# A change to a kernel

A Trainium2 kernel in Tile. Each change is traced through the code before it is run; then its result is given, and at the end why.

## The inputs

From the reference program:

~~~python
D_MODEL = 1024
BATCH = 1
SEQ = 256
DEPTH = 2
EPS = 1e-6
GLA_HEADS = 4
GLA_DK = 128
GLA_DV = 256
GLA_GATE_RANK = 16
GLA_GATE_TAU = 16.0
GLA_CHUNK = 64
GLA_PROJ = GLA_HEADS * (2 * GLA_DK + 2 * GLA_DV) + GLA_GATE_RANK
SWA_HEADS = 16
SWA_KV_HEADS = 4
SWA_GROUP = SWA_HEADS // SWA_KV_HEADS
SWA_HEAD_DIM = 64
SWA_WINDOW = 128
SWA_BLOCK = 128
ROT_DIM = SWA_HEAD_DIM // 4
ROPE_THETA = 500000.0
PEER_HEADS = 8
PEER_N_KEYS = 128
PEER_EXPERTS = PEER_N_KEYS * PEER_N_KEYS
PEER_TOPK = 16
PEER_QDIM = 256
PEER_BLOCK = 128
CHUNK = 64
Q_BLOCK = 128
D_FF = 4 * D_MODEL
A_HEADS = 4
A_DQK = 128
A_DV = D_MODEL // A_HEADS
B_HEADS = 8
B_NOPE = 128
B_ROPE = 64
B_VDIM = D_MODEL // B_HEADS
B_QLORA = 384
B_KVLORA = 256
ROPE_THETA_2 = 10000.0
N_A = DEPTH // 2
N_B = DEPTH - N_A
A_PROJ = A_HEADS * (2 * A_DQK + A_DV) + D_MODEL + 2 * A_HEADS
_drawn_inputs = setup_inputs
def setup_inputs(seed=0):
    out = dict(first_inputs(seed))
    for name, value in second_inputs(seed + 1).items():
        if name != "x":
            out[name + "_2"] = value
    return out
def setup_inputs(seed=0):
    import zlib
    import numpy as np
    out = dict(_drawn_inputs(seed))
    spreads = {}
    factors = {'norm_g': 3.314,
     'gla_b_g2': 4.359,
     'gla_norm_g': 7.062,
     'kv_mod_b': 6.407,
     'kv_norm_g': 8.0,
     'swa_sinks': 8.0,
     'mod_b_2': 2.682,
     'norm_g_2': 3.094,
     'a_head_norm_2': 8.0,
     'b_q_norm_2': 8.0,
     'kv_mod_b_2': 8.0,
     'kv_norm_2': 8.0,
     'kv_lora_norm_2': 8.0}
    for name, (base, spread) in spreads.items():
        noise = np.random.default_rng([zlib.crc32(name.encode()), seed]).standard_normal(out[name].shape)
        drawn = base * np.exp(spread * noise) if base else spread * noise
        out[name] = __import__('jax').numpy.asarray(drawn.astype(out[name].dtype))
    for name, factor in factors.items():
        out[name] = (out[name] * factor).astype(out[name].dtype)
    return out
~~~

## The kernel

This version passes the check below. Parts that the changes do not touch are left out, as marked.

~~~python
from collections import deque
from contextlib import ExitStack
import numpy as np
import concourse.bass as bass
import concourse.tile as tile
from concourse import act_sets, mybir
from concourse._compat import with_exitstack
F32 = mybir.dt.float32
F32R = mybir.dt.float32r
I32 = mybir.dt.int32
U32 = mybir.dt.uint32
AF = mybir.ActivationFunctionType
ALU = mybir.AluOpType
X = mybir.AxisListType.X
PSUM = bass.MemoryType.PSUM
TABLES = {n: i for i, n in enumerate(act_sets.set_names())}
T = 256
D = 1024
KD = D // 128
# ... lines 20 to 41 left out
):
    _cst(_n, _k)
def _constants():
    p = np.arange(128)
    f = np.arange(128)
    out = {}
    out["ident"] = np.eye(128)
    out["iota"] = np.tile(f, (128, 1))
    def rot(head, half):
        r = np.zeros((128, 128))
        for h in range(0, 128, head):
            for d in range(half):
                r[h + d, h + d + half] = -1.0
                r[h + d + half, h + d] = 1.0
        return r.T
    out["rot1"] = rot(64, 8)
    out["rot2"] = rot(64, 32)
    out["cmask"] = (p[:, None] <= f[None, :]) & (p[:, None] // 64 == f[None, :] // 64)
    swa = np.full((128, 384), NEG)
    swa[:, :128][p[:, None] >= f[None, :]] = 0.0
    m = np.arange(256)
    rel = p[:, None] + 128 - m[None, :]
    swa[:, 128:][(rel >= 0) & (rel < 128)] = 0.0
    out["swa"] = swa
    mla = np.full((128, 384), NEG)
    mla[:, :128][p[:, None] // 64 >= f[None, :] // 64] = 0.0
    mla[:, 128:][(128 + p[:, None]) // 64 >= m[None, :] // 64] = 0.0
    out["mla"] = mla
    sel = np.zeros((128, 4, 128))
    for h in range(4):
        sel[32 * h, h, :] = 1.0
    out["sel"] = sel.reshape(128, 512)
    return np.concatenate([out[n] for n in CONST if n != "_n"], 1).astype(np.float32)
def _inv_freqs():
    f = np.float32
    i1 = f(500000.0) ** (-np.arange(0, 16, 2, dtype=f) / f(16))
    i2 = f(10000.0) ** (-np.arange(0, 64, 2, dtype=f) / f(64))
    c1 = np.zeros(128, f)
    c2 = np.zeros(128, f)
    for h in range(0, 128, 64):
        c1[h:h + 8] = i1
        c1[h + 8:h + 16] = i1
        c2[h:h + 32] = i2
        c2[h + 32:h + 64] = i2
    return c1, c2
def _om(w):
    k, n = w.shape
    w = w.reshape(k // 128, 128, n // 128, 128)
    return [w[:, :, j].transpose(1, 0, 2).reshape(128, k) for j in range(n // 128)]
def _kom(w):
    k, n = w.shape
    b = w.reshape(k // 128, 128, n // 128, 128).transpose(1, 0, 2, 3).reshape(128, -1)
    return [b[:, i:i + 1024] for i in range(0, b.shape[1], 1024)]
def _km(w):
    return [w[k:k + 128] for k in range(0, w.shape[0], 128)]
def _pad(w, n):
    return np.concatenate([w, np.zeros((w.shape[0], n - w.shape[1]), w.dtype)], 1)
def _weight_chunks(a):
    c = []
    def zipped(*lists):
        return [x for group in zip(*lists) for x in group]
    w = a["gla_w_in"][0]
    c += zipped(_km(w[:, 2048:3072]), _km(w[:, 1024:2048]))
    c += _om(_pad(w[:, 3072:3088], 128))
    c += zipped(_om(w[:, 512:1024]), _om(w[:, :512]))
    c += _km(a["gla_w_out"][0])
    def peer(l):
        q = a["peer_w_q"][l]
        r = _kom(q[:, :384]) + _kom(q[:, 384:896]) + _om(q[:, 896:])
        u = a["peer_u"][l].reshape(128, 128, 8, 128)
        v = a["peer_v"][l].reshape(128, 128, 1024)
        r += [u[:, j].transpose(2, 1, 0).reshape(128, 1024) for j in range(128)]
        r += [v[:, j] for j in range(128)]
        return r
    c += peer(0)
    kv = a["kv_w"]
    c += _kom(kv)
    heads = []
    for j in range(8):
        lo = 8 * (j // 4) + j % 4
# ... lines 122 to 128 stand in the diff
        w1 = a["ffn_w1_2"][l]
        r = _kom(w1[:, :128 * GROUP])
        w1 = _om(w1)
        w2 = _km(a["ffn_w2_2"][l])
        r += w1[GROUP:LEAD]
        for j in range(32):
            r += w1[j + LEAD:j + LEAD + 1] + [w2[j]]
        return r
    w = a["a_w_in_2"][0]
    kq = [x for h in range(0, 512, 128) for x in (w[:, 512 + h:640 + h], w[:, h:h + 128])]
    c += _kom(np.concatenate([np.repeat(w[:, 3072:3080], 32, axis=1)] + kq[:2], 1))
    c += _km(w[:, 1024:2048])
    c += [x for m in kq[2:] for x in _om(m)]
    og = w[:, 2048:3072].reshape(4, 2, 128, 2, 512).transpose(3, 0, 2, 1, 4)
    c += [og[e, i].reshape(128, 1024) for e in range(2) for i in range(4)]
    c += _km(a["a_w_out_2"][0])
    c += ffn(0)
    wd = a["w_dkv_2"]
    c += _kom(np.concatenate([wd, wd[:, 256:320]], 1))
    c += _kom(a["b_w_qa_2"][0])
    wu = a["w_ukv_2"].reshape(256, 8, 256)
    kn = _om(wu[:, :, :128].reshape(256, 1024))
    c += [np.concatenate(kn[4 * i:4 * i + 4], 1) for i in range(2)]
    c += _km(wu[:, :, 128:].reshape(256, 1024))
    wb = a["b_w_qb_2"][0].reshape(384, 8, 192)
    for j in range(4):
        rope = np.concatenate([wb[:, 2 * j, 128:], wb[:, 2 * j + 1, 128:]], 1)
        c.append(np.concatenate(_om(rope) + _om(wb[:, 2 * j, :128]), 1))
        c += _om(wb[:, 2 * j + 1, :128])
    c += _km(a["b_w_o_2"][0])
    c += ffn(1)
    return c
def _widths():
    full = 1024
    w = [full] * (1 + 4 + 4 + 8 + 8 + 8)
    w += [full] * (16 + 128 + 128)
    w += [full] * (2 + 2 + 8 + 8)
    w += [full] * (16 + 128 + 128)
    w += [full] * (2 + 4 + 4 + 8 + 8 + 8 + 64)
    w += [full] * (3 + 3 + 2 + 2)
    w += [768, 384] * 4
    w += [full] * (8 + 64)
    return w
WIDTHS = _widths()
MOD_ORDER = []
def _mods(base, parts):
    for q in parts:
        MOD_ORDER.extend(range(base + 8 * q, base + 8 * q + 8))
for _k in range(8):
    MOD_ORDER.extend((8 + _k, _k))
_mods(0, (2, 4, 3, 5))
_mods(96, (1, 0))
_mods(48, (1, 0, 2, 4, 3, 5))
_mods(112, (1, 0, 2, 4, 3, 5))
_mods(208, (1, 0))
_mods(160, (1, 0, 2, 4, 3, 5))
def _mod_tiles(a):
    def rows(w):
        return w.T.reshape(-1, 128, D)
    every = [rows(a["mod_w"][0]), rows(a["mod_w"][1]), rows(a["kv_mod_w"]),
             rows(a["mod_w_2"][0]), rows(a["mod_w_2"][1]), rows(a["kv_mod_w_2"])]
    out = np.empty((224, 128, D), np.float32)
    starts = (0, 48, 96, 112, 160, 208)
    where = {n: i for i, n in enumerate(MOD_ORDER)}
    for s, r in zip(starts, every):
        for i in range(r.shape[0]):
            out[where[s + i]] = r[i]
    return out
def _columns(a):
    def col(v):
        return np.asarray(v).reshape(-1, 128).T
    i1, i2 = _inv_freqs()
    g = a["a_b_gates_2"][0]
    parts = {
        "modb": np.concatenate([col(a["mod_b"]), col(a["kv_mod_b"]), col(a["mod_b_2"]),
                                col(a["kv_mod_b_2"])], 1),
        "norm_g": col(a["norm_g"]), "kv_norm_g": col(a["kv_norm_g"]),
        "final_g": col(a["final_norm_g"]), "norm_g2": col(a["norm_g_2"]),
        "kv_norm2": col(a["kv_norm_2"]), "b_g2": col(a["gla_b_g2"]),
        "b_q_norm": col(a["b_q_norm_2"]), "kv_lora": col(a["kv_lora_norm_2"]),
# ... lines 209 to 214 left out
class Stream:
    RAW, HI, LO = 3, 3, 3
    def __init__(self, k, dram):
        self.k, self.nc, self.dram = k, k.nc, dram
        self.off = [0]
        for w in WIDTHS:
            self.off.append(self.off[-1] + 128 * w)
# ... lines 222 to 250 left out
    def next(self, budget=1400, prepare=True):
        i = self.at
        if prepare:
            self.prepare()
            self.k.pump(budget)
        self.at += 1
        return self.hi.pop(i), self.lo.pop(i)
class Region:
    def __init__(self, ap):
        self.ap, self.at, self.tags = ap, 0, {}
    def tile(self, shape, dtype, name=None, tag=None, bufs=1):
        n = int(np.prod(shape[1:]))
        key = tag or name
        if key not in self.tags:
            self.tags[key] = ([self.cut(n) for _ in range(bufs)], [0])
        tiles, at = self.tags[key]
        at[0] += 1
        t = tiles[at[0] % bufs]
        return t if dtype == F32 else t.bitcast(dtype)
# ... lines 270 to 273 left out
class Stats:
    def __init__(self, k, pool, dim, n, dst=None, tag=""):
        self.k, self.pool, self.dim, self.n, self.dst, self.tag = k, pool, dim, n, dst, tag
        self.seen, self.squares, self.ready, self.first = 0, deque(), deque(), True
        self.ss = k.pw([128, T])
    def add(self, src, scale=1.0):
        q = self.pool.tile([128, T], F32, name="sq", tag="sq" + self.tag, bufs=6)
        self.k.nc.scalar.activation(q, src, AF.Square, scale=scale)
        self.squares.append((self.seen, q))
        self.seen += 1
    def pairs(self, lag=0):
        while self.squares and self.squares[0][0] + lag < self.seen:
# ... lines 286 to 294 left out
            self.ready.append((i, q))
# ... lines 296 to 314 left out
class Fold:
    def __init__(self, k, pool, a, b, squares=None, name="xa", second=None, prep=()):
        self.k, self.a, self.second, self.prep = k, a, second, prep
# ... lines 318 to 321 left out
        if second is not None:
            self.stats.append(Stats(k, squares, D, KD, tag="2"))
# ... lines 324 to 329 left out
    def tile(self, d):
        nc, k = self.k.nc, self.k
        hi, lo = (t[:, d, :T] for t in self.x)
        a = self.a[:, d:d + 1]
        nc.scalar.activation(hi, k.x[:, d], AF.Copy, scale=a)
        for i, st in enumerate(self.stats):
            st.add(k.x[:, d], self.second[:, d:d + 1] if i else 1.0)
        self.end()
        self.late = lambda: nc.vector.scalar_tensor_tensor(lo, k.x[:, d], a, hi.bitcast(F32), op0=ALU.mult,
                                                           op1=ALU.subtract)
        if d % 2:
            for st in self.stats:
                st.pairs(2)
        k.prepare(self.prep, d)
# ... lines 344 to 358 left out
class Kernel:
    def __init__(self, ctx, tc, ins, out, dump=None, stop=None):
# ... lines 361 to 364 left out
        self.live = []
        self.later = ExitStack()
        self.dump_to, self.stop = dump or {}, stop
    def pump(self, budget):
        self.credit = min(self.credit + budget, 2 * budget)
        while self.credit > 0 and self.bg:
            cost = next(self.bg[0], None)
# ... lines 372 to 377 left out
        if self.mod_gen is not None:
            self.mod_due += self.mod_rate
            while self.mod_due >= 1 and self.mod_gen is not None:
                self.mod_due -= 1
                if next(self.mod_gen, None) is None:
# ... lines 383 to 385 left out
    def finish_mods(self):
        for _ in self.mod_gen or ():
            pass
        self.mod_gen = None
    def finish(self, gen):
        while gen in self.bg:
            for _ in self.bg[0]:
# ... lines 393 to 405 left out
    def pw(self, shape):
        return self.psum.tile(shape, F32, name="w", tag="w", bufs=4)
    def pacc(self):
        return [self.psum.tile([128, 512], F32, name="acc", tag="acc", bufs=4) for _ in range(4)]
# ... lines 410 to 418 left out
    def linear(self, out, x, chunk, n=KD, at=0):
        wh, wl = chunk
        for k in range(n):
            s = slice((at + k) * 128, (at + k + 1) * 128)
            self.mm3(out, (wh[:, s], wl[:, s]), (x[0][:, k], x[1][:, k]), k == 0, k == n - 1)
    def linears(self, outs, x, each=lambda: None):
        n = len(outs)
        for c in range(n):
            wh, wl = self.w.next()
            for k in range(8 * c // n, (8 * c + 7) // n + 1):
                js = [j for j in range(n) if 8 * c <= k * n + j < 8 * c + 8]
                for ws, xs in ((wh, x[0]), (wl, x[0]), (wh, x[1])):
                    for j in js:
                        i = k * n + j - 8 * c
                        self.nc.tensor.matmul(outs[j], ws[:, i * 128:(i + 1) * 128], xs[:, k],
                                              start=k == 0 and ws is wh and xs is x[0],
                                              stop=k == KD - 1 and xs is x[1], skip_group_check=True)
            each()
    def first_linears(self, outs, f):
        r = []
        left = [len(outs)]
        def each():
            left[0] -= 1
            if left[0] == 1:
                self.w.prepare()
                r.append(f.close())
        self.linears(outs, f.x, each)
        return r[0]
    def accumulate(self, acc, chunk, x, first, last, each=lambda d: None):
# ... lines 448 to 454 left out
    def tokens(self, acc, x, chunk, k, first, last):
        wh, wl = chunk
        for b in range(2):
            t = slice(b * 128, (b + 1) * 128)
            for (xs, ws, f, l) in ((0, 0, first, False), (0, 1, False, False), (1, 0, False, last)):
                for h in range(2):
                    s = slice(h * 512, (h + 1) * 512)
                    self.nc.tensor.matmul(acc[2 * b + h], x[xs][:, k, t], (wh, wl)[ws][:, s],
                                          start=f, stop=l, skip_group_check=True)
    def mods(self, lo, hi, pool, bufs, ahead=2, each=False, c=None):
# ... lines 465 to 477 left out
        for i in range(lo, hi):
# ... lines 479 to 481 left out
            self.nc.vector.scalar_tensor_tensor(t, t, 1.0, self.cact, op0=ALU.mult, op1=ALU.mult,
                                                accum_out=self.modc[:, n:n + 1])
            if each:
                self.nc.vector.tensor_add(self.modc[:, n:n + 1], self.modc[:, n:n + 1], self.col("modb", n))
            elif n % 8 == 7:
                self.nc.vector.tensor_add(self.modc[:, n - 7:n + 1], self.modc[:, n - 7:n + 1],
# ... lines 488 to 508 left out
    def gain(self, pool, sc, g, name):
        a = pool.tile([128, 8], F32, name=name, tag=name)
        self.nc.vector.scalar_tensor_tensor(a, self.modc[:, sc:sc + 8], 1.0, g, op0=ALU.add,
                                            op1=ALU.mult)
        return a
    def pair(self, pool, n, name, bufs=1):
# ... lines 515 to 523 left out
    def normed(self, pool, srcs, r, a, b, name, after=lambda d: None, prep=((0, 3, 3),)):
        nc = self.nc
        h = self.pair(pool, len(srcs), name) if isinstance(name, str) else name
        late = None
        for d, s in enumerate(srcs):
            late = self.normed_tile(pool, s, r, a[:, d:d + 1], None if b is None else b[:, d:d + 1], h, d, late)
            after(d)
            self.prepare(prep, d)
        late()
        return h
# ... lines 534 to 539 left out
    def columns(self, pool, r, name):
        p = self.pw([128, 2, 128])
# ... lines 542 to 563 left out
    def xs(self):
        return [self.x[:, d] for d in range(KD)]
    def split(self, pool, src, shape, name, bufs=2):
# ... lines 567 to 571 left out
    def evacuate(self, acc, dst):
        for i, (a, d) in enumerate(zip(acc, dst)):
            (self.nc.vector.tensor_copy if i % 2 else self.nc.scalar.copy)(d, a)
    def add_gated(self, acc, x, g, a, b, second=None, prep=()):
        self.folds = ExitStack()
        F = self.folds.enter_context(self.tc.tile_pool(name=f"fold{g}", bufs=1, side="right", reuse_waits="tile"))
        f = Fold(self, F, a, b, F, second=second, prep=prep)
        chunk = self.w.next(prepare=False)
        self.w.prepare(-1)
        f.shift()
        def each(d):
            self.nc.vector.scalar_tensor_tensor(self.x[:, d], self.part(acc, d), self.modc[:, g + d:g + d + 1],
# ... lines 584 to 588 left out
    def add_sandwich(self, pool, acc, x, g, gn):
        nc = self.nc
        gg = self.late.tile([128, 8], F32, name="gg", tag="gg")
        nc.vector.tensor_mul(gg, self.modc[:, g:g + 8], gn)
        y = self.late.tile([128, KD, T], F32, name="y", tag="y")
        chunk = self.w.next(prepare=False)
# ... lines 595 to 611 left out
    def refresh(self, s, between=lambda: None):
        y, r, _ = self.sandwich
# ... lines 614 to 617 left out
    def fold(self, pool, a, b, prep=()):
        f = Fold(self, pool, a, b, pool, prep=prep)
# ... lines 620 to 673 left out
    def rotate(self, pool, ps, rot, cos, sin, outs, xs=None):
        nc = self.nc
        if xs is None:
            xs = pool.tile([128, T], F32, name="rx", tag="rx", bufs=3)
            nc.scalar.copy(xs, ps)
        yield
        p = self.pw([128, T])
        nc.tensor.matmul(p, rot, xs, start=True, stop=True)
        t = pool.tile([128, T], F32, name="rt", tag="rt", bufs=2)
        nc.vector.tensor_mul(t, p, sin)
        nc.vector.tensor_mul(xs, xs, cos)
        for part, dst in outs:
            nc.vector.tensor_add(dst[part], xs[part], t[part])
        yield
    def run(self):
        nc, tc, ctx = self.nc, self.tc, self.ctx
        self.wpool = ctx.enter_context(tc.tile_pool(name="wpool", bufs=1))
        self.keep = ctx.enter_context(tc.tile_pool(name="keep", bufs=1))
        self.psum = ctx.enter_context(tc.tile_pool(name="psum", bufs=1, space=PSUM))
# ... lines 693 to 699 left out
        self.modc = self.keep.tile([128, 224], F32, name="modc")
# ... lines 701 to 720 left out
    def step(self):
        for g in list(self.live):
            try:
                next(g)
            except StopIteration:
                self.live.remove(g)
# ... lines 727 to 733 left out
    def head_out(self, o2, h, out, g):
        nc = self.nc
        p = self.pw([128, 2, T])
# ... lines 737 to 747 left out
    def states(self, kd, v, dec, S, width):
        nc = self.nc
        for n in range(3):
            p = self.pw([128, width])
# ... lines 752 to 765 left out
    def gla(self):
        with self.tc.tile_pool(name="gla", bufs=1, reuse_waits="tile") as P:
            self._gla(P)
    def _gla(self, P):
# ... lines 770 to 774 left out
        for _ in range(3):
            next(mods)
        w.load(2)
        self.r = self.rstd(P, self.xs(), D, self.act_c)
        h = self.pair(P, KD, "h")
        og, acc = [self.pw([128, 512]) for _ in range(4)], self.pacc()
        ga = P.tile([128, 8], F32, name="ga")
        for k in range(KD):
            next(mods)
            next(mods)
# ... lines 785 to 787 left out
            nc.vector.scalar_tensor_tensor(ga[:, k:k + 1], self.modc[:, 8 + k:9 + k], 1.0, self.col("norm_g", k),
                                           op0=ALU.add, op1=ALU.mult)
            w.high(2 * k + 1)
            low = self.normed_tile(P, self.x[:, k], self.r, ga[:, k:k + 1], self.modc[:, k:k + 1], h, k,
# ... lines 792 to 795 left out
            self.tokens(og, h, w.next(prepare=False), k, k == 0, k == KD - 1)
# ... lines 797 to 803 left out
            self.tokens(acc, h, w.next(prepare=False), k, k == 0, k == KD - 1)
# ... lines 805 to 840 left out
        def gates(i):
            s = slice(2 * i, 2 * i + 2)
            e1, e2, e3, bb = E1[:, s], E2[:, s], E3[:, s], b[:, s]
            z = self.pw([128, 2, T])
# ... lines 845 to 868 left out
        def head(hd):
# ... lines 870 to 874 left out
            pt = self.pw([128, 2, 128])
            for t in range(2):
                nc.tensor.transpose(pt[:, t], E3[:, hd, t * 128:(t + 1) * 128], self.ident)
            ps = self.pw([128, 2, 128])
# ... lines 879 to 892 left out
            po = self.pw([128, 2, 256])
# ... lines 894 to 906 left out
        acc = self.pacc()
        starts = {1: [gates(0)], 2: [gates(1)], 6: [head(0)], 7: [head(1)], 8: [head(2)], 9: [head(3)]}
        for n in range(19):
            if n == 7:
                self.mod_rate = 1.75
            if n < 9:
                p = self.pw([128, T])
                self.linear(p, h, w.next())
# ... lines 915 to 922 left out
            else:
                i = n - 12
                self.accumulate(acc, w.next(), (oT[0][:, i], oT[1][:, i]), i == 0, False)
            self.live += starts.get(n, [])
            self.step()
        self.finish_mods()
        self.add_gated(acc, (oT[0][:, 7], oT[1][:, 7]), 16, self.gain(P, 32, self.col("norm_g", 8, 8), "ua"),
                       self.modc[:, 24:32], prep=())
    def peer(self, l):
        nc, tc, w = self.nc, self.tc, self.w
        base = 48 * l
        with tc.tile_pool(name=f"peer{l}", bufs=1, reuse_waits="tile") as Q, ExitStack() as first:
            AG = [None, Q.tile([128, 128 - self.NA, T], F32, name="AG")]
            with tc.tile_pool(name=f"peeru{l}", bufs=1, reuse_waits="tile") as P:
                self._peer_u(P, AG, l, base, first)
            with tc.tile_pool(name=f"peerv{l}", bufs=1, reuse_waits="tile") as P:
# ... lines 939 to 941 left out
                for j in range(127):
# ... lines 943 to 947 left out
                    if j == self.NA + 14:
# ... lines 949 to 957 left out
                        if l == 0:
                            scratch = [AG[1][:, i] for i in range(3)]
                            scratch[0] = scratch[0].bitcast(I32)
                            self.bg.append(self.rope("inv1", *self.rotary, scratch))
                    self.accumulate(acc, w.next(), wp.pop(j), j == 0, False)
                self.finish_mods()
                self.tables("natural_log_exp_and_others")
                if l == 0:
                    a = self.gain(P, 104, self.col("kv_norm_g", 0, 8), "na")
                    self.add_gated(acc, wp.pop(127), base + 40, a, self.modc[:, 96:104], prep=((0, 4, 4),))
                else:
                    a = self.gain(P, 120, self.col("norm_g2", 0, 8), "na")
                    nc.vector.tensor_mul(a, a, self.col("final_g", 0, 8))
                    self.add_gated(acc, wp.pop(127), base + 40, a, self.modc[:, 112:120],
                                   root, prep=((0,3,4),))
# ... lines 973 to 975 left out
    def _peer_u(self, P, AG, l, base, front):
# ... lines 977 to 1014 left out
        def topk_head(hd):
# ... lines 1016 to 1029 left out
            for n, (s, b) in enumerate(each):
# ... lines 1031 to 1033 left out
            for n, (s, b) in enumerate(each):
# ... lines 1035 to 1037 left out
            for n, (s, b) in enumerate(each):
                nc.vector.tensor_reduce(IS[:, b, s, hd], eq[:, n], axis=X, op=ALU.add)
            yield 1350
        def topk_end():
# ... lines 1042 to 1055 left out
            for b in range(2):
                p = self.pw([128, 3, 128])
# ... lines 1058 to 1065 left out
        acc = self.pacc()
# ... lines 1067 to 1107 left out
        def query(i, p, r=None):
            q = Z.tile([128, T], F32, "q", bufs=4)
            if r is None:
                nc.scalar.copy(q, p)
            else:
                self.folded(R, p, r, q)
            yield
            ps = self.pw([128, 2, 128])
            for b in range(2):
                nc.tensor.matmul(ps[:, b], q[:, b * 128:(b + 1) * 128], sk[:, i % 2], start=True, stop=True)
            nc.scalar.copy(S[:, :, i // 2, i % 2], ps)
            if i % 2:
                self.bg.append(topk_head(i // 2))
                if i == 15:
                    self.bg.append(TK)
            yield
        TK, PL = topk_end(), place()
        outs = [self.pw([128, T + 2]) for _ in range(3)]
        r = self.first_linears(outs, self.f)
        self.folds.close()
        self.later.close()
        AG[0] = front.enter_context(tc.tile_pool(name=f"first{l}", bufs=1, side="right", reuse_waits="tile")
                                    ).tile([128, self.NA, T], F32, name="AGf")
        def first(d):
            if 0 <= d < 0 + 3:
                self.live.append(query(d - 0, outs[d - 0], r))
                next(self.live[-1])
        self.normed(R, self.xs(), r, a, self.modc[:, base + 24:base + 32], h, first, ((0,1,3),(1,4,6)))
        outs = [b[:, :T] for b in acc]
        self.linears(outs, h)
        for i, p in enumerate(outs):
            self.live.append(query(3 + i, p))
        self.step()
        for i in range(7, 16):
            p = self.pw([128, T])
            if i == 9:
                self.tables("gelu_and_others")
            self.linear(p, h, w.next(1800))
            self.live.append(query(i, p))
            self.step()
        def evac(j, p):
            n = done["tokens"]
            if n < T:
                nc.scalar.activation(self.ag(AG, j)[:, n:], p[:, n:], AF.Gelu)
            if n:
                ge = P.tile([128, T], F32, name="ge", tag="ge", bufs=2)
                nc.scalar.activation(ge[:, :n], p[:, :n], AF.Gelu)
                ag = self.ag(AG, j)
                nc.vector.tensor_mul(ag[:, :n], ag[:, :n], ge[:, :n])
            done["tiles"] = j + 1
        prev = None
        for j in range(128):
            if j == 90:
                self.finish(TK)
            if TK not in self.bg and not self.live and PL is not None:
                if next(PL, None) is None:
                    PL = None
            ch = w.next()
            p = self.pw([128, T])
            self.linear(p, h, ch)
            self.step()
            if prev is not None:
                evac(*prev)
            prev = (j, p)
        evac(*prev)
        for _ in PL or ():
            pass
    def swa(self):
        with self.tc.tile_pool(name="swa", bufs=1, reuse_waits="tile") as P:
            self._swa(P)
    def _swa(self, P):
        nc, w = self.nc, self.w
        rot = self.const("rot1", P)
        mask = self.const("swa", P)
        kz = P.tile([128, 4, T], F32, name="kz")
        nc.gpsimd.memset(kz, 0.0)
        vz = P.tile([128, 4, 2, 128], F32, name="vz")
        nc.gpsimd.memset(vz, 0.0)
        a2 = self.gain(P, 56, self.col("norm_g", 16, 8), "qa")
        f = self.f
# ... lines 1188 to 1194 stand in the diff
        vs = P.tile([128, 2, T], F32, name="vs")
        def keys(i):
            self.folded(P, outs[i], r, ks[:, i])
            yield
            yield from self.rotate(P, None, rot, cos, sin, [(slice(0, 64), kz[:, 2 * i]),
                                                            (slice(64, 128), kz[:, 2 * i + 1])], ks[:, i])
        def values(i):
            self.folded(P, outs[2 + i], r, vs[:, i])
            yield
            p = self.pw([128, 2, 128])
            for b in range(2):
                nc.tensor.transpose(p[:, b], vs[:, i, b * 128:(b + 1) * 128], self.ident)
            for g in range(2):
                c = slice(64 * g, 64 * g + 64)
                nc.scalar.copy(vz[:, 2 * i + g, :, c], p[:, :, c])
            yield
        self.live += [keys(0), keys(1), values(0), values(1)]
        oT = self.pair(P, 8, "oT")
        def attend(j, p):
            q = P.tile([128, T], F32, name="q", tag="q", bufs=4)
            yield from self.rotate(P, p, rot, cos, sin, [(slice(0, 128), q)])
            sm = P.tile([128, 2, 384], F32, name="sm", tag="sm", bufs=4)
            st = P.tile([128, 2, 12], F32, name="st", tag="st", bufs=4)
            kv = 2 * (j // 4)
            heads = (8 * (j // 4) + j % 4, 8 * (j // 4) + j % 4 + 4)
            for e in range(2):
                ps = self.pw([128, 384])
                nc.tensor.matmul(ps[:, 0:128], q[:, 0:128], kz[:, kv + e, 0:128], start=True, stop=True)
                nc.tensor.matmul(ps[:, 128:384], q[:, 128:256], kz[:, kv + e], start=True, stop=True)
                nc.vector.scalar_tensor_tensor(sm[:, e], ps, 0.125, mask, op0=ALU.mult, op1=ALU.add)
            yield from self.softmax(P, sm, st, [self.col("sinks", hd) for hd in heads])
            pT = yield from self.transposed(P, sm)
            po = self.pw([128, T])
            for e in range(2):
                nc.tensor.matmul(po[:, :128], vz[:, kv + e, 0], pT[e][:, 0], start=e == 0, stop=e == 1)
            for e in range(2):
                nc.tensor.matmul(po[:, 128:], vz[:, kv + e, 0], pT[e][:, 1], start=e == 0, stop=False)
# ... lines 1232 to 1251 stand in the diff
                       self.gain(P, 80, self.col("norm_g", 24, 8), "ua"), self.modc[:, 72:80], prep=())
    def softmax(self, P, sm, st, sinks):
        nc = self.nc
        rm = st[:, :, 0:3]
        parts = [(e, b, (slice(0, 128), slice(128, 384))[b]) for e in range(2) for b in range(2)]
        nc.vector.tensor_reduce(rm, sm.rearrange("p e (m k) -> p e m k", m=3), axis=X, op=ALU.max)
        nc.vector.tensor_tensor(rm[:, :, 1:2], rm[:, :, 1:2], rm[:, :, 2:3], op=ALU.max)
        if sinks is not None:
            for e in range(2):
                nc.vector.tensor_scalar(rm[:, e, 0:2], rm[:, e, 0:2], sinks[e], None, op0=ALU.max)
            for e in range(2):
                nc.vector.tensor_scalar(st[:, e, 8:10], rm[:, e, 0:2], sinks[e], -1.0, op0=ALU.subtract,
                                        op1=ALU.mult)
        nc.vector.tensor_scalar(st[:, :, 4:6], rm[:, :, 0:2], -1.0, None, op0=ALU.mult)
        yield
        for e, b, s in parts:
            nc.scalar.activation(sm[:, e, s], sm[:, e, s], AF.Exp, bias=st[:, e, 4 + b:5 + b],
                                 accum_out=st[:, e, 6 + b:7 + b])
        if sinks is not None:
            nc.scalar.activation(st[:, :, 8:10], st[:, :, 8:10], AF.Exp)
            nc.vector.tensor_add(st[:, :, 6:8], st[:, :, 6:8], st[:, :, 8:10])
        nc.vector.reciprocal(st[:, :, 10:12], st[:, :, 6:8])
        yield
        for e, b, s in parts:
            nc.scalar.activation(sm[:, e, s], sm[:, e, s], AF.Copy, scale=st[:, e, 10 + b:11 + b])
        yield
    def transposed(self, P, sm):
        nc, out = self.nc, []
        for e in range(2):
            pt = self.pw([128, 3, 128])
            for m in range(3):
                nc.tensor.transpose(pt[:, m], sm[:, e, m * 128:(m + 1) * 128], self.ident)
            t = P.tile([128, 3, 128], F32, name="pT", tag="pT", bufs=4)
            nc.scalar.copy(t, pt)
            out.append(t)
        yield
        return out
    def final_norm(self):
        for d in range(KD):
            self.nc.vector.scalar_tensor_tensor(self.x[:, d], self.x[:, d], self.col("final_g", d), self.r,
                                                op0=ALU.mult, op1=ALU.mult)
            yield 700
    def mlstm(self):
        with self.tc.tile_pool(name="mlstm", bufs=1, reuse_waits="tile") as P, ExitStack() as later:
            self._mlstm(P, later)
    def _mlstm(self, P, later):
        nc, w = self.nc, self.w
        H = 4
        cmask = self.const("cmask", P)
        sel = self.const("sel", P)
        reset = P.tile([128, 4, 64], F32, name="reset")
        nc.gpsimd.memset(reset, 1.0)
        nc.gpsimd.memset(reset[:, :, 0:1], 0.0)
        low = P.tile([128, 4, 64], F32, name="low")
        nc.gpsimd.memset(low, 0.0)
        nc.gpsimd.memset(low[:, :, 0:1], -3.0e38)
        kd = P.tile([128, H, 2, 2, 128], F32, name="kd")
        nc.gpsimd.memset(kd, 0.0)
        qz = P.tile([128, H, 2, 2, 128], F32, name="qz")
        nc.gpsimd.memset(qz, 0.0)
        v = P.tile([128, 2, H, 258], F32, name="v")
        nc.gpsimd.memset(v[:, :, :, 256:258], 1.0)
        mp = P.tile([128, 5], F32, name="mp")
        nc.gpsimd.memset(mp, 0.0)
        ip = P.tile([128, 4, 64], F32, name="ip")
        fp = P.tile([128, 4, 64], F32, name="fp")
        flat = lambda t: t.rearrange("p c s -> p (c s)")
        ks = P.tile([128, H, T], F32, name="ks")
        qs = P.tile([128, H, T], F32, name="qs")
        A = P.tile([128, 4, 64], F32, name="A")
        B = P.tile([128, 4, 64], F32, name="B")
        rows = P.tile([128, 2, 4, 64], F32, name="rows")
        M, W = rows[:, 0], rows[:, 1]
        three = P.tile([128, 2, 4, 64], F32, name="three")
        wk, fl = three[:, 0], three[:, 1]
        cc = P.tile([128, 3, 2, H], F32, name="cc")
        ss = P.tile([128, H, 2], F32, name="ss")
        rr = P.tile([128, H, 2], F32, name="rr")
        dn = P.tile([128, H, 2], F32, name="dn")
        dec = P.tile([128, H, 4], F32, name="dec")
        def gates():
# ... lines 1333 to 1354 left out
            for i, t in enumerate((A, wk, fl)):
                p = self.pw([128, 2, 128])
# ... lines 1357 to 1360 left out
        def head(hd):
            pb = self.pw([128, 512])
# ... lines 1363 to 1375 left out
            pt = self.pw([128, 2, 128])
            for t in range(2):
                nc.tensor.transpose(pt[:, t], ks[:, hd, t * 128:(t + 1) * 128], self.ident)
            ps = self.pw([128, 2, 128])
# ... lines 1380 to 1393 left out
            po = [self.pw([128, 258]) for _ in range(2)]
# ... lines 1395 to 1419 left out
        outs = [self.pw([128, T + 2]) for _ in range(2)]
        outs += [self.psum.tile([128, 512], F32, name="acc", tag="acc", bufs=4)[:, :T + 2] for _ in range(2)]
# ... lines 1422 to 1442 left out
        h = self.normed(P, self.xs(), r, a, self.modc[:, 112:120], "h", products)
# ... lines 1444 to 1446 left out
        acc = self.pacc()
        for k in range(KD):
            self.tokens(acc, h, w.next(), k, k == 0, k == KD - 1)
            if k == 0:
                self.start_mods(self.mods(186, 200, P, 3, 2, c="c2"), 0.7)
            if k == 1:
                self.live.append(gates())
            self.step()
# ... lines 1455 to 1457 left out
        for n in range(6):
            p = self.pw([128, T])
            self.linear(p, h, w.next())
# ... lines 1461 to 1465 left out
            if n in starts:
                self.live.append(starts.pop(n))
            self.step()
        for e in range(2):
            acc = [self.psum.tile([128, 512], F32, name="acc", tag="acc", bufs=4) for _ in range(2)]
            for c in range(4):
                wh, wl = w.next()
                for kk in range(2):
                    k, s = 2 * c + kk, slice(512 * kk, 512 * kk + 512)
                    for b in range(2):
                        t = slice(b * 128, (b + 1) * 128)
                        for m, (x, y) in enumerate(((0, wh), (0, wl), (1, wh))):
                            nc.tensor.matmul(acc[b], h[x][:, k, t], y[:, s], start=k == 0 and m == 0,
                                             stop=k == KD - 1 and m == 2, skip_group_check=True)
                self.step()
# ... lines 1481 to 1484 left out
            self.live += [gated(2 * e), gated(2 * e + 1)]
        acc = self.pacc()
        for i in range(7):
            self.accumulate(acc, w.next(), (oT[0][:, i], oT[1][:, i]), i == 0, False)
            self.step()
        assert not self.live
        self.finish_mods()
        self.add_sandwich(P, acc, (oT[0][:, 7], oT[1][:, 7]), 112 + 16, self.col("norm_g2", 8, 8))
    def ffn(self, l):
        nc, w = self.nc, self.w
        base = 112 + 48 * l
        with self.tc.tile_pool(name=f"ffn{l}", bufs=1, reuse_waits="tile") as P:
            a = self.gain(P, base + 32, self.col("norm_g2", 32 * l + 16, 8), "fa")
            f = self.fold(P, a, self.modc[:, base + 24:base + 32], ((1,4,6),))
            def square(p):
# ... lines 1500 to 1505 left out
                y.append((h, l))
# ... lines 1507 to 1509 left out
            outs = [self.pw([128, T + 2]) for _ in range(3)]
            outs.append(self.psum.tile([128, 512], F32, name="acc", tag="acc", bufs=4)[:, :T + 2])
            r = self.first_linears(outs, f)
            y = deque()
            def linear():
                p = self.pw([128, T + 2])
                self.linear(p, f.x, w.next())
                return p
            live = [square(p) for p in outs]
            for n in (0, 1, 0, 0):
                next(live[n])
            w.prepare()
            for n in (1, 1, 2, 3, 2, 3, 2, 3):
                next(live[n])
            def up():
                p = linear()
                w.high(w.at + w.HI)
                up = square(p)
                next(up)
                next(up)
                return up
            for j in range(31):
# ... lines 1532 to 1537 left out
                chunk = w.next()
                if j + LEAD < 32:
                    next(last)
# ... lines 1541 to 1543 left out
            if l == 1:
                self.sandwich[2](5, 6, 7)
                for i, d in enumerate((0, 2, 4, 6)):
# ... lines 1547 to 1549 left out
    def mla(self):
        with self.tc.tile_pool(name="mla", bufs=1, reuse_waits="tile") as P:
            self._mla(P)
    def _mla(self, P):
# ... lines 1554 to 1559 left out
        a2 = self.gain(P, 168, self.col("norm_g2", 32, 8), "qa")
        f = self.fold(P, a1, self.modc[:, 208:216], ())
# ... lines 1562 to 1564 left out
        f2 = Fold(self, P, a2, self.modc[:, 160:168], name="xb", prep=())
# ... lines 1566 to 1572 left out
        outs2 = [self.pw([128, T + 2]) for _ in range(2)] + banks[3:]
# ... lines 1574 to 1585 left out
        self.live.append(parts())
        self.linears(outs2, f2.x, self.step)
# ... lines 1588 to 1592 left out
        for i in range(2):
            ch = w.next()
            for j in range(2):
                p = self.psum.tile([128, 2, T], F32, name="acc", tag="acc", bufs=4)
                for e in range(2):
                    self.linear(p[:, e], cn, ch, 2, 4 * j + 2 * e)
                k = 4 * i + 2 * j
                nc.vector.tensor_tensor(kn[:, k:k + 2], p, rk[:, None, :].to_broadcast([128, 2, T]), op=ALU.mult)
            self.step()
        for j in range(3):
            self.folded(P, outs2[j], r, qa[:, j])
# ... lines 1604 to 1608 left out
        acc = self.pacc()
        for k in range(2):
            self.tokens(acc, cn, w.next(), k, k == 0, k == 1)
# ... lines 1612 to 1615 left out
        def attend(j, p, q2):
            qr = P.tile([128, T], F32, name="qr", tag="qr", bufs=3)
            yield from self.rotate(P, p, rot, cos, sin, [(slice(0, 128), qr)])
            sm = P.tile([128, 2, 384], F32, name="sm", tag="sm", bufs=4)
            st = P.tile([128, 2, 12], F32, name="st", tag="st", bufs=4)
            for e in range(2):
                hd = 2 * j + e
                ps = self.pw([128, 384])
                nc.tensor.matmul(ps[:, 0:128], q2[:, e, 0:128], kn[:, hd, 0:128], start=True, stop=False)
                nc.tensor.matmul(ps[:, 0:128], qr[:, 0:128], kr[:, e, 0:128], start=False, stop=True)
                nc.tensor.matmul(ps[:, 128:384], q2[:, e, 128:256], kn[:, hd], start=True, stop=False)
                nc.tensor.matmul(ps[:, 128:384], qr[:, 128:256], kr[:, e], start=False, stop=True)
                for b, s in enumerate((slice(0, 128), slice(128, 384))):
                    nc.vector.scalar_tensor_tensor(sm[:, e, s], ps[:, s], rqc[:, b:b + 1], mask[:, s],
                                                   op0=ALU.mult, op1=ALU.add)
            yield from self.softmax(P, sm, st, None)
            pT = yield from self.transposed(P, sm)
            for e in range(2):
                hd = 2 * j + e
                s = slice(hd * 128, (hd + 1) * 128)
                po = self.pw([128, T])
                nc.tensor.matmul(po[:, :128], v[:, 0, s], pT[e][:, 0], start=True, stop=True)
                nc.tensor.matmul(po[:, 128:], v[:, 0, s], pT[e][:, 1], start=True, stop=False)
                nc.tensor.matmul(po[:, 128:], v[:, 1, s], pT[e][:, 2], start=False, stop=True)
                nc.scalar.copy(oT[0][:, hd], po)
                nc.vector.tensor_sub(oT[1][:, hd], po, oT[0][:, hd].bitcast(F32))
            yield
        for j in range(4):
            q2 = P.tile([128, 2, T], F32, name="q2", tag="q2", bufs=3)
            ch = w.next()
            pr = self.pw([128, T])
            self.linear(pr, qn, ch, 3, 0)
            p = self.pw([128, T])
            self.linear(p, qn, ch, 3, 3)
            self.live.append(attend(j, pr, q2))
            self.step()
# ... lines 1652 to 1654 left out
            p = self.pw([128, T])
            self.linear(p, qn, w.next(), 3, 0)
# ... lines 1657 to 1660 left out
            self.step()
        acc = self.pacc()
        for j in range(7):
            self.accumulate(acc, w.next(), (oT[0][:, j], oT[1][:, j]), j == 0, False)
            self.step()
        assert not self.live
# ... lines 1667 to 1697 left out
~~~

## The check

Each version is built for the chip and then run in the instruction-level simulator with its race detector on. The run must end, and the outputs must be finite and agree with the reference within bounds. A version can fail by a data race, a semaphore race, a deadlock, NaN or inf, wrong values, a read of memory that it has not written, or a refusal by the build. The simulator fills memory that was never written with NaN and refuses most reads of bytes that still belong to an earlier tile. Tile gives a tile its slot at its first write; tiles of one tag take their slots in the order in which the code first writes them, while other ready work may be reordered; a deadlock over slots is found when the kernel is built.

## Change 1, to the kernel above

~~~diff
--- before.py
+++ after.py
@@ -122,7 +122,7 @@
         heads += [lo, lo + 4]
     wq = a["swa_w_q"][0].reshape(D, 16, 64)[:, heads].reshape(D, D)
     wo = a["swa_w_out"][0].reshape(16, 64, D)[heads].reshape(D, D)
-    c += _kom(wq[:, :256]) + _om(wq[:, 256:])
+    c += _kom(wq[:, :384]) + _om(wq[:, 384:])
     c += _km(wo)
     c += peer(1)
     def ffn(l):
@@ -1188,7 +1188,7 @@
         outs = [self.pw([128, T + 2]) for _ in range(3)]
         outs.append(self.psum.tile([128, 512], F32, name="acc", tag="acc", bufs=4)[:, :T + 2])
         r = self.first_linears(outs, f)
-        h = self.normed(P, self.xs(), r, a2, self.modc[:, 48:56], "h")
+        h = self.normed(P, self.xs(), r, a2, self.modc[:, 48:56], "h", prep=((0,0,2),(1,4,5)))
         self.folds.close()
         cos, sin = self.rotary
         ks = P.tile([128, 2, T], F32, name="ks")
@@ -1232,20 +1232,22 @@
                 nc.tensor.matmul(po[:, 128:], vz[:, kv + e, 1], pT[e][:, 2], start=False, stop=e == 1)
             nc.scalar.copy(oT[0][:, j], po)
             nc.vector.tensor_sub(oT[1][:, j], po, oT[0][:, j].bitcast(F32))
-            yield
-        outs2 = [self.psum.tile([128, T], F32, name="acc", tag="acc", bufs=4) for _ in range(2)]
+        outs2 = [self.psum.tile([128, T], F32, name="acc", tag="acc", bufs=4) for _ in range(3)]
         self.linears(outs2, h, self.step)
-        self.live += [attend(j, p) for j, p in enumerate(outs2)]
+        self.live += [attend(j, p) for j, p in enumerate(outs2[:2])]
         self.step()
+        p = outs2[2]
         acc = self.pacc()
-        for n in range(2, 15):
+        for n in range(3, 15):
             if n < 8:
-                p = self.pw([128, T])
-                self.linear(p, h, w.next())
-                self.live.append(attend(n, p))
+                q = self.pw([128, T])
+                self.linear(q, h, w.next())
             else:
                 i = n - 8
                 self.accumulate(acc, w.next(), (oT[0][:, i], oT[1][:, i]), i == 0, False)
+            if n < 9:
+                self.live.append(attend(n - 1, p))
+                p = q
             self.step()
         assert not self.live
         self.add_gated(acc, (oT[0][:, 7], oT[1][:, 7]), 48 + 16,
~~~

### Trace

1. The hunks, in order.
- Hunk 1: the k-major part of `wq` grows from 256 to 384 columns (`_kom`), and the `_om` part shrinks from 6 to 5 chunks. It touches the DRAM weight stream order.
- Hunk 2: `normed` gets `prep=((0,0,2),(1,4,5))` in place of the default `((0,3,3),)`. It touches the weight preparation.
- Hunk 3a: the trailing `yield` of `attend` goes.
- Hunk 3b: `outs2` grows from 2 to 3 tiles of PSUM tag "acc" (bufs=4). Only the first two get `attend` at once, and `p = outs2[2]` is kept.
- Hunk 3c: the loop runs n=3..14. `attend(n - 1, p)` starts one trip after its projection, and a new name `q` holds a tile of tag "w" (bufs=4).

2. Chunk count. `_kom` of 384 columns yields 8×3×128 = 3072 floats per row, so 3 chunks. `_om` of 640 columns yields 5. The total is 8, which matches the third entry of `(2 + 2 + 8 + 8)`. Consumption is 3 in `linears`, 5 at n=3..7, 7 at n=8..14 and 1 in `add_gated`: 16, against 2+6+7+1 before. The stream stays aligned.

3. Index in `linears`, n=3. `_kom` orders blocks k-major, block k×3+j. Chunk 0: k in range(0,3), blocks 0..7, with k=2 giving j=0,1. Chunk 1: k in range(2,6), k=2 gives j=2 (block 8, i=0), k=5 gives j=0 (block 15). Chunk 2: k=5 gives j=1,2, up to block 23. `start` falls on k=0 for each j, each in its own bank. All 24 blocks land once.

4. `prep`. The bodies of `prepare` are left out. A two-triple form, `((0,1,3),(1,4,6))`, is printed in `_peer_u`, which shows the shape is accepted, and `next` still calls `self.prepare()`. Nothing further follows from the printed lines.

5. Timeline of `attend`. Steps: S1 copies `p` to `rx` (the last read of `p`). S2 takes a rotate "w" tile. S3 takes two score tiles and runs the first softmax part. S4 and S5 finish softmax. S6 takes two `pt` tiles. S7 takes `po` and writes `oT[:, j]`. Without the final `yield`, S7 ends in StopIteration and the generator leaves `live` in the same step.

6. Is `oT[:, i]` written before `accumulate` reads it? attend(0) and attend(1) have S1 in the step before the loop, S2 at n=3 and S7 at the step of n=8. attend(j), j≥2, is appended at n=j+1, so S1 is at n=j+1 and S7 at n=j+7. `accumulate` reads `oT[:, i]` at n=8+i, before that trip's `self.step()`.
- i=1: read at n=9, written at step 8. In order.
- i=2: read at n=10, written at step 9. In order.
- i=6: read at n=14, written at step 13. In order.
- i=7: written at step 14, read in `add_gated`, and `assert not self.live` holds through hunk 3a.
- i=0: read at n=8, before step 8, and S7 of attend(0) comes at step 8. This one needs a recount.

7. Recount for attend(0). The yields are: `rotate` 2, `softmax` 3, `transposed` 1, six in all. The seventh `next` runs the `po` matmuls and the two writes of `oT`. The lines of `attend`, `rotate`, `softmax` and `transposed` are all printed, so no yield is hidden. After the change the `next` calls are: pre-loop step (1), n=3 (2), 4 (3), 5 (4), 6 (5), 7 (6), 8 (7). At n=8 the loop body runs `self.accumulate(acc, w.next(), (oT[0][:, 0], oT[1][:, 0]), True, False)` first and `self.step()` last. The seventh `next` therefore comes after the read in program order.

8. Check against the passing code. There the calls were pre-loop (1), n=2 (2), ..., n=7 (7), so `oT[:, 0]` was written at step 7, one trip ahead of the read at n=8. attend(7) started at n=7, had S7 at n=13 and StopIteration at n=14, which fits the assert exactly. The count of seven is thus confirmed. The change removes the trip n=2 and with it one step for attend(0) and attend(1). The third `self.step` inside `linears` does not help, since `attend` joins `live` only after `linears` returns.

9. What the read meets. `oT = self.pair(P, 8, "oT")` is made just before `attend`. The body of `pair` is left out, and so is the body of `accumulate`, which takes the two slices as matmul operands. The only printed writers of `oT` are the `nc.scalar.copy` and `tensor_sub` in S7, the earliest at step 8. At n=8 no part of `oT` has been written. Tile derives dependencies from program order, so the matmuls at n=8 have no producer to wait on, and the later write is ordered after them. They read SBUF bytes that were never written under this name. With `i == 0` as the first of the group, that input would seed all of `acc`. The tile has no slot until its first write, which leaves room for a refusal at build, but no printed line shows such a check.

10. Tag "acc". Before `outs2`, `outs[3]` holds one slot, and 1+3 = 4 fits. Its reader `values(1)` folds at the first step inside `linears`. `pacc()` takes four more tiles, first written at n=8. By then `outs2[0]` and `outs2[1]` were read in the pre-loop step and `outs2[2]` at step 3, in S1 of attend(2). Every release precedes the new writes, so no cycle forms here.

11. Tag "w". `q` from trip n is now held until step n+1. Trip 3: q3, then two rotate tiles, each released by its DVE `tensor_mul`. Trip 4: q4 beside q3, then four score tiles and one rotate tile pass through the two free slots. The readers of the score tiles depend on their matmuls and on `sm` slots. The copy of q3, S1 of attend(3), needs an `rx` slot out of 3: those of attend(0) and attend(1) were released at step 3. At most two slots are pinned, and transient tiles drain through the others. Trips 5 to 7 repeat this pattern, and q7 is read at step 8.

12. Tags `sm`, `st` (bufs=4) live S3 to S6. At step 7 attend(0) and attend(1) are in S6, attend(2) and attend(3) hold the other two slots, and attend(4) enters S3 after the first two in list order. Their transposes free the slots it needs. `pT` (bufs=4) is full at step 7 and freed by the `po` matmuls at step 8, ahead of attend(2)'s copies. At n=8 `p = q` rebinds `p` to the same q7, and the name `p` is not read again.

13. Weighing. Stream order, indices and slot counts close. The one fault is the `accumulate` at n=8, which reads `oT[0][:, 0]` and `oT[1][:, 0]` one step before attend(0) writes them. It follows from program order and so holds on every schedule. It should appear as a read of unwritten or foreign SBUF bytes, ahead of any NaN reaching `acc`; a refusal at build of a read before the tile's first write ranks second.

Verdict before the run: it reads memory that it has not written, or goes out of bounds (chance of passing: 4 in 100).

### Result

The version read memory that it had not written, or went out of bounds.

~~~text
RuntimeError: Attempt to read data for sbuf tensor oTh_12734 (id: 1615) accessed memory that's potentially conflicting with
  - AG_1469 (line 935, id: 223)
~~~

## Trying a fix

Steps 7 and 9 found this fault. The message's `oTh_12734` (id 1615) is the unwritten `oT[0]` read at n=8; its bytes still belong to `AG_1469` (id 223, line 935). A repair must supply the seventh `next` of attend(0) before that trip: one more `self.step()` before the loop.

~~~diff
--- before.py
+++ after.py
@@ -1237,4 +1237,5 @@
         self.live += [attend(j, p) for j, p in enumerate(outs2[:2])]
         self.step()
+        self.step()
         p = outs2[2]
         acc = self.pacc()
~~~

Both first generators now take calls one and two before the loop and call seven at n=7, so `oT[:, 0]` is written one trip before its read; attend(2) to attend(7) keep their trips and the assert holds. At n=6 the four `sm` slots and four `pT` slots just suffice. At n=3 the held `q` leaves three "w" slots for four score tiles, which drain. A value or race fault hidden behind the first read remains possible. Chance of passing: 87 in 100.

The patched version passed the check.

The run confirms the recount: with one more call, attend(0) writes `oT[:, 0]` before the read at n=8, so the patch cures the fault on the check (the patched version was not run on a chip). It gives up the projection trip between the first two calls of attend(0) and attend(1). The try's "must" is too strict: an extra step at any later place ahead of the read, trip n=8 included, would also supply the call, and running each trip's `self.step()` before its `accumulate` would put the write ahead of the read without an extra call (neither was run). The new `prep` passed with the rest; no run tested that hunk alone.

## Why change 1 failed

The rule is Tile's: dependencies follow program order, so a read traced before the first write has no producer to wait on. The kernel before the change was protected by trip n=2, whose `self.step()` put the writes of attend(0) at step 7, one trip ahead of their reader.

A chip would be harmed too (not run): the matmuls would take leftover bytes, likely of `AG`, in place of the output of heads 0 and 4 and add the product into `acc`.

The trace in hindsight. Step 7 decided it, and step 8 confirmed the count on the earlier kernel. One detail of step 12 is false: `st` is last read in S5, by the `AF.Copy` activations of `softmax`, and only `sm` lives to S6; the slot count still closes. The result settles the doubt of steps 9 and 13: the build did not refuse the read before the first write, and the simulator stopped on foreign bytes. Step 4 rested on the left-out `prepare`; the failing run could not clear the new `prep` values, but the patched version keeps them and passed. Step 9 rested on the left-out `pair` and `accumulate`. The slot counts of steps 10 to 12 agree with the program having been built.

To carry over. When a change shortens or shifts a loop that advances generators one `next` per trip, count the yields up to each write and set that trip against the trip of the first reader. Do this for the generators started before the loop as well as those started inside it.
